# A change to a kernel

A Trainium2 kernel in raw Bass. Each change is traced through the code before it is run; then its result is given, and at the end why.

## The inputs

From the reference program:

~~~python
D_MODEL = 2048
BATCH = 1
SEQ = 256
DEPTH = 2
N_EVEN = (DEPTH + 1) // 2
N_ODD = DEPTH // 2
A_HEADS = 8
A_DK = 128
A_DV = 128
A_QK = A_HEADS * A_DK
A_WIDTH = A_HEADS * A_DV
B_HEADS = 8
B_DK = 128
B_DV = 128
B_QK = B_HEADS * B_DK
B_WIDTH = B_HEADS * B_DV
CONV_K = 4
CHUNK = 64
EVEN_IN = 2 * A_QK + 2 * A_WIDTH + 2 * B_QK + 2 * B_WIDTH + 2 * B_HEADS
EVEN_OUT = A_WIDTH + B_WIDTH
C_HEADS = 16
C_GROUPS = 4
C_HPG = C_HEADS // C_GROUPS
C_DK = 128
C_DV = 128
C_Q = C_HEADS * C_DK
C_KV = C_GROUPS * C_DK
CMP_LEN = 32
CMP_STRIDE = 16
SEL_BLOCK = 64
N_SEL = 8
WINDOW = 512
Q_BLOCK = 128
SEL_Q_BLOCK = 64
SEL_FORCE = 1e4
ODD_IN = C_Q + 6 * C_KV + 3 * C_HEADS
ODD_OUT = C_HEADS * C_DV
D_FF = -(-8 * D_MODEL // (3 * 256)) * 256
NORM_EPS = 1e-6
NEG_INF = -1e30
HEAD_DIM = 64
MIX_WIDTH = D_MODEL // 4
BRANCH_W = MIX_WIDTH // 2
N_HEADS = BRANCH_W // HEAD_DIM
N_IN_PARTS = 8
ROPE_THETA = 10000.0
DIL_PAIRS = ((128, 1), (512, 4), (2048, 16))
DIL_STEPS = 128
def setup_inputs(seed=0):
    out = dict(first_inputs(seed))
    for name, value in second_inputs(seed + 1).items():
        if name != "x":
            out[name + "_2"] = value
    return out
def setup_inputs(seed=0):
    import zlib
    import numpy as np
    out = dict(_drawn_inputs(seed))
    spreads = {}
    factors = {'norm_g_2': 8.0, 'diff_lam_2': 8.0, 'diff_subln_g_2': 50.02, 'final_norm_g_2': 8.061}
    for name, (base, spread) in spreads.items():
        noise = np.random.default_rng([zlib.crc32(name.encode()), seed]).standard_normal(out[name].shape)
        drawn = base * np.exp(spread * noise) if base else spread * noise
        out[name] = __import__('jax').numpy.asarray(drawn.astype(out[name].dtype))
    for name, factor in factors.items():
        out[name] = (out[name] * factor).astype(out[name].dtype)
    return out
~~~

## The kernel

This version passes the check below. Parts that the changes do not touch are left out, as marked.

~~~python
from contextlib import ExitStack
import numpy as np
import concourse.bass as bass
from concourse import mybir
F32 = mybir.dt.float32
F32R = mybir.dt.float32r
U32 = mybir.dt.uint32
ALU = mybir.AluOpType
ACTF = mybir.ActivationFunctionType
AX = mybir.AxisListType.X
D = 2048
NKT = 16
# ... lines 13 to 23 left out
def constants():
# ... lines 25 to 43 left out
    for i in range(2):
        nk = 128 * (i + 1)
# ... lines 46 to 75 left out
class Steps:
# ... lines 77 to 88 left out
    def of(self, *name):
        return self, self.at.get(name, 0)
    def last(self):
        return (self, self.n) if self.n else (None, 0)
# ... lines 93 to 97 left out
        self.now, self.turn, self.stamp, self.before = [None] * 8, [0] * 8, 0, {}
# ... lines 99 to 102 left out
        self.before[name], self.now[b], self.where[name] = self.now[b], name, b
# ... lines 104 to 106 left out
    def ap(self, *name):
        return self.aps[self.where[name]]
    def empty(self, steps, *name):
        up = steps.inc(*name)
        self.emptied[name] = steps.last()
        return up
# ... lines 113 to 118 left out
    def wait_ge(self, steps, n):
        if steps is None or isinstance(self.engine, Silent):
            return
        assert n > 0
        place = steps.place[n]
        if place > self.seen.get(id(steps.line), 0):
            self.seen[id(steps.line)] = place
            self.engine.wait_ge(steps.sem, n)
def bc(ap, n):
    return ap.unsqueeze(2).to_broadcast([ap.shape[0], ap.shape[1], n])
def rep(ap, n):
    return ap.unsqueeze(1).to_broadcast([ap.shape[0], n, ap.shape[1]])
def v3(ap, a):
    return ap.rearrange("p (a b) -> p a b", a=a)
# ... lines 133 to 145 left out
class Order:
# ... lines 147 to 154 left out
    def behind(self, n, step):
        yield from self.need(step)
        while self.slot < self.done[step] + n:
            yield
# ... lines 159 to 167 left out
def pause(n):
    for _ in range(n):
        yield
# ... lines 171 to 173 left out
def write_order(slots):
# ... lines 175 to 201 left out
    def cols(st, sink):
# ... lines 203 to 205 left out
        late = None
        for c, wd in enumerate(WIDTHS[st]):
            if wd < 64:
# ... lines 209 to 214 left out
                late = c
                continue
            elif c or st == 0:
                for k in range(0, NKT, 2):
# ... lines 219 to 224 left out
                    if late is not None:
# ... lines 226 to 228 left out
                        late = None
# ... lines 230 to 332 left out
        yield from pause(behind or (1 if k in LEFT[st][-4:] else 2))
# ... lines 334 to 383 left out
    def gdn():
# ... lines 385 to 391 left out
        for hf in range(2):
            for i in range(2):
                yield from need(("gates1",), ("cv_n", hf, 0), ("cv_n", hf, 1), ("cv_out", hf, 2, i))
                for name, n in (("gd_a", 2), ("gd_b", 1), ("gd_c", 1), ("gd_d", 1)):
                    put(name, hf, i)
                    yield from pause(n)
# ... lines 398 to 415 left out
    def hgrn(hf):
# ... lines 417 to 430 left out
        yield from pause(2)
        yield from need(*[("hg_v", 0, 1)] * hf)
        put("hg_g", hf)
        yield from pause(2)
        for l in range(7):
            put("hg_l", hf, l)
            yield from pause(2)
# ... lines 438 to 454 left out
    def compress():
        for part in range(2):
# ... lines 457 to 461 left out
            yield from pause(3)
# ... lines 463 to 468 left out
            yield from pause(2)
# ... lines 470 to 484 left out
    def scores(u, i):
        yield from need(("cm_o", 0), ("cm_o", 1), ("gt",))
        for g in (u, u + 2):
            yield from need(("n", 512 * g, i))
            yield from pause(i + (g < 3))
# ... lines 490 to 502 left out
    def sums(g, i, br):
        yield from o.behind(1, ("sm", g, i, br))
        put("sx", g, i, br)
    def values(u, i, brs):
        for n, (g, br) in enumerate((g, br) for g in (u, u + 2) for br in brs):
# ... lines 508 to 512 left out
            if (g, br) == (1, 2):
                yield from pause(2)
            if g < 2 and br == 2:
                yield from pause(i)
            yield from o.behind(2 + (g < 3), ("sm", g, i, br))
# ... lines 518 to 520 left out
    def setup(st, chunk, turned):
        yield from need(("z2", st, chunk, 0), ("z2", st, chunk, 1))
        if turned:
            for name in ("rope_c", "rope_s", "rope"):
                put(name, st, chunk)
                yield
        yield
        put("feat", st, chunk)
# ... lines 529 to 535 stand in the diff
        put("pl_x", br, 1, i)
    def plain(br, par, i):
        yield from o.behind(2, ("pl_x", br, par, i))
        put("pl_t", br, par, i)
        yield from need(("z2", 4, 2 * br + 1, 1))
        yield
        if br == 0:
            yield from pause(i)
        put("pl_o", br, par, i)
        yield
    def close(st, chunk, *parts):
        yield from need(("z2", st, chunk, 1))
        put("gate2", st, chunk)
        yield
        for i, made in enumerate(parts):
            yield from need(*made)
# ... lines 552 to 558 stand in the diff
        put("df_x", 2 * pair + 1, i)
    def diff(h, i):
        yield from o.behind(2, ("df_x", h, i))
        put("df_a", h, i)
        yield from pause(2)
        put("df_t", h, i)
        yield from need(("z2", 5, 1, 1))
        yield from pause(1 + h // 2)
        put("df_o", h, i)
        yield
    def close_diff():
        yield from need(*[("df_o", h, i) for h in range(4) for i in range(2)])
        put("y2d")
        yield from pause(2)
        put("y2n")
        yield
        put("y2g")
        put("silu")
# ... lines 577 to 583 stand in the diff
        put("st_x", 2 * pair + 1)
    def stick(h):
        yield from o.behind(4 - h + h // 2, ("st_x", h))
        put("st_l", h)
        yield
        put("st_m", h)
        yield from pause(2)
        put("st_a", h)
        yield
        put("st_w", h)
        yield from need(("z2", 5, 3, 1))
        yield
# ... lines 596 to 614 left out
          *[scores(u, i) for u in range(2) for i in range(2)],
          *[operand(2, k, *[("pv", k // 4, i, 2) for i in range(2)]) for k in range(0, 16, 2)])
    put("gb", 2)
    right(2)
    cross(2)
    ffn(3)
# ... lines 621 to 628 stand in the diff
    right(4)
# ... lines 630 to 637 stand in the diff
    right(5)
    cross(5)
    return o.steps
def weight_slots(A):
    slots = []
    def cols(w, n0, n1):
# ... lines 644 to 648 left out
    def rows(w, st):
        for k, hf in row_order(st):
            slots.append((w[128 * k:128 * k + 128, 1024 * hf:1024 * hf + 1024].unsqueeze(1), 1, 1024))
    def ffn(l):
# ... lines 653 to 655 left out
        rows(A["ffn_w_down"][l], 2 * l + 1)
    for w, table, out, l in (("ab_w_in", EVEN, "ab_w_out", 0), ("nsa_w_in", NSA, "nsa_w_out", 1)):
# ... lines 658 to 662 left out
        rows(A[out][0], 2 * l)
        ffn(l)
    for l in range(2):
        for c in PARTS2:
            cols(A["w_in_2"][l], 512 * c, 512 * c + 512)
        rows(A["w_out_2"][l], 4 + l)
    return slots
def build(nc, A, out):
    with ExitStack() as ctx:
# ... lines 672 to 683 left out
        WORK = sb("WORK", 10752)[:]
        big_at = -(-nc.sbuf_base // 32) * 32
        BIG = sb("BIG", 2 * CHUNKS_EVEN)[:]
# ... lines 687 to 703 left out
        banks = Banks([PS[:, i, :] for i in range(8)])
# ... lines 705 to 737 left out
        Y, LTM, S, U = KT, QT, w3(5120, 512, 4), KB
# ... lines 739 to 744 left out
        HX, HK, HQ, HA = (WORK[:, a:a + 1024] for a in (5632, 6656, 7680, 9472))
        HLN = [Z[:, :, 1024 + 512 * hf:1536 + 512 * hf] for hf in range(2)]
        HA4 = HA.rearrange("p (h i n) -> p h i n", h=4, i=2)
        def of_chunk(x, i):
            return v3(x, 4)[:, :, 128 * i:128 * i + 128]
# ... lines 750 to 774 left out
        NT = [[v3(BIG[:, SP0 + 4096 + 512 * j:SP0 + 4608 + 512 * j], 4),
               v3(BIG[:, SP0 + 2048 + 1024 * j:SP0 + 3072 + 1024 * j], 8)] for j in range(2)]
        NT_ORDER = (((0, 0), (0, 1), (2, 0), (2, 1), (0, 2), (2, 2)), ((1, 0), (1, 1), (1, 2), (3, 0), (3, 1), (3, 2)))
# ... lines 778 to 793 left out
        LC, CA, LTT = BIG[:, 4288:4672], BIG[:, 4672:5056], BIG[:, 5056:5184]
# ... lines 795 to 802 left out
        def rope_of(st, chunk):
# ... lines 804 to 810 left out
            def pair(ap):
# ... lines 812 to 824 left out
        def plain_of(br, par, i):
            u, nk = 2 * br + par, 128 * (i + 1)
            base = (WORK[:, 0:1536], WORK[:, 7168:8704], TB, BIG[:, 13696:15232])[u]
            s = 8 * (2 * u + i)
            return (v3(base[:, 512 * i:512 * i + 2 * nk], 2), base[:, 512 * i + 2 * nk:512 * i + 4 * nk],
                    ST2[:, s:s + 8], nk)
        def diff_of(h, i):
            nk = 128 * (i + 1)
            base = TB if h == 3 else WORK[:, 5120 + 1152 * h:6272 + 1152 * h]
            s = 8 * (2 * h + i)
            return (v3(base[:, 384 * i:384 * i + 2 * nk], 2), base[:, 384 * i + 2 * nk:384 * i + 3 * nk],
                    ST2[:, s:s + 8], nk)
# ... lines 837 to 850 left out
        home, before, held = [], [], [None] * (NW + NX)
# ... lines 852 to 866 left out
        p_mm, p_ut, p_gd, p_cv, p_hg, p_ns, p_b2 = (
            steps("s_pe_" + n, pe) for n in ("weights", "operand", "gdn", "conv", "hgrn", "nsa", "block2"))
        a_hi, a_ut, a_ff, a_z, a_nm, a_gd, a_cv, a_hg, a_og, a_ns, a_b2 = (
            steps("s_act_" + n, act) for n in ("weights", "operand", "ffn", "sink", "norm", "gdn", "conv", "hgrn",
                                               "gate", "nsa", "block2"))
        v_lo, v_ut, v_ff, v_nm, v_gd, v_cv, v_hg, v_og, v_ns, v_b2, v_rs = (
            steps("s_dve_" + n, dve) for n in ("weights", "operand", "ffn", "norm", "gdn", "conv", "hgrn",
                                               "gate", "nsa", "block2", "root"))
# ... lines 875 to 878 left out
        d_first, d_gain, d_const, d_gb, d_small, d_ntab, d_w1, d_tab2, d_out = (
# ... lines 880 to 895 left out
        def tensor(e):
# ... lines 897 to 1173 left out
            def hg_g(hf):
                for i in range(2):
                    b = take("hg", hf, i)
                    on.wait_ge(*a_hg.of("hq", hf, i))
                    on.wait_ge(*a_hg.of("k", hf))
                    for h in range(4):
                        x = e.matmul(b[:, 128 * h:128 * h + 128], of_chunk(HK, i)[:, h], of_chunk(HQ, i)[:, h],
                                     start=True, stop=True)
# ... lines 1182 to 1194 stand in the diff
            def hg_7(hf):
                b = take("h7", hf)
                on.wait_ge(*v_hg.of("up", hf, 7))
                for h in range(4):
                    x = e.matmul(b[:, 128 * h:128 * h + 128], of_chunk(HK, 0)[:, h], of_chunk(HQ, 1)[:, h],
# ... lines 1200 to 1244 left out
            def cm_o(part):
                b = take("cm_o", part)
                on.wait_ge(*v_ns.of("hc", part))
                on.wait_ge(*d_ntab.of("all"))
# ... lines 1249 to 1272 left out
            def sc(g, i, br):
# ... lines 1274 to 1282 left out
                nk = 128 * (i + 1)
                on.wait_ge(*a_ns.of("kt", g, br - 1))
                for hb in range(i + 1):
                    b = take("sc", g, i, br, hb)
                    for j, h in enumerate(range(2 * hb, 2 * hb + 2) if i else range(4)):
                        x = e.matmul(b[:, nk * j:nk * j + nk], Q[:, h], K[:, br - 1, 0:nk], start=True, stop=True)
                    x.then_inc(*p_ns.inc("sc", g, i, br, hb))
            @step
            def pt(g, i, br):
                P = nsa_p(g, i, br)
                n = 15 if br == 0 else 128
                on.wait_ge(*(v_ns.of("mc", g, i) if br == 0 else a_ns.of("ex", g, i, br, 3)))
                for kk in range(1 if br == 0 else i + 1):
                    b = take("pt", g, i, br, kk)
                    for h in range(4):
                        x = e.transpose(b[0:n, 128 * h:128 * h + 128], P[:, h, 128 * kk:128 * kk + n], ident)
                    x.then_inc(*p_ns.inc("pt", g, i, br, kk))
            @step
            def pv(g, i, br):
                T = NT[g % 2][i]
# ... lines 1303 to 1309 left out
                for h in range(4):
                    o = b[:, 128 * h:128 * h + 128]
                    if br == 0:
                        x = e.matmul(o, T[0:15, h], VC[0:15, g], start=True, stop=True)
                        continue
                    c = (3584, 4608)[br - 1] + 128 * g
                    for kk in range(kn):
                        x = e.matmul(o, T[:, 4 * kk + h], ZN[:, kk, c:c + 128], start=kk == 0, stop=kk == kn - 1)
                x.then_inc(*p_ns.inc("pv", g, i, br))
            @step
            def feat(st, chunk):
                for a in (0, 2):
# ... lines 1322 to 1330 left out
                    x.then_inc(*p_b2.inc("feat", st, chunk, a))
            @step
            def pl_s(br, i):
                nk = 128 * (i + 1)
                b = [take("pl_s", br, par, i) for par in range(2)]
                on.wait_ge(*a_b2.of("feat", 4, 2 * br, 2))
                for j in range(2):
                    for par in range(2):
                        q, k = qk_of(4, 2 * br, par + 2 * j)
                        x = e.matmul(b[par][:, nk * j:nk * j + nk], q[:, 128 * i:128 * i + 128], k[:, 0:nk],
                                     start=True, stop=True)
                        if j == 1:
                            x.then_inc(*p_b2.inc("pl_s", br, par, i))
            @step
            def pl_t(br, par, i):
                P, T, s, nk = plain_of(br, par, i)
                b = take("pl_t", br, par, i)
                on.wait_ge(*a_b2.of("pl_x", br, par, i, 1))
# ... lines 1349 to 1354 left out
            def pl_o(br, par, i):
                P, T, s, nk = plain_of(br, par, i)
# ... lines 1357 to 1367 left out
            def df_s(pair, i):
                nk = 128 * (i + 1)
                heads = (2 * pair, 2 * pair + 1)
                b = {h: take("df_s", h, i) for h in heads}
                on.wait_ge(*a_b2.of("feat", 5, 0, 2))
                for j in range(2):
                    for h in heads:
                        q, k = qk_of(5, 0, h, j)
                        x = e.matmul(b[h][:, nk * j:nk * j + nk], q[:, 128 * i:128 * i + 128], k[:, 0:nk],
                                     start=True, stop=True)
                        if j == 1:
                            x.then_inc(*p_b2.inc("df_s", h, i))
            @step
            def df_t(h, i):
                P, T, s, nk = diff_of(h, i)
# ... lines 1383 to 1388 left out
            def df_o(h, i):
                P, T, s, nk = diff_of(h, i)
# ... lines 1391 to 1442 left out
        def scalar(e):
# ... lines 1444 to 1716 left out
            def hg_q(hf):
                if hf:
                    on.wait_ge(*p_hg.of("s7", 0))
                for i in range(2):
                    on.wait_ge(*p_hg.of("q", hf, i))
                    e.activation(of_chunk(HQ, i), v3(banks.ap("hq", hf, i), 4),
                                 ACTF.Copy).then_inc(*banks.empty(a_hg, "hq", hf, i))
            @step
            def hg_k(hf):
                on.wait_ge(*v_hg.of("sp", hf))
                e.activation(HK, HK, ACTF.Exp, scale=-1.0).then_inc(*a_hg.inc("k", hf))
# ... lines 1728 to 1789 left out
            def sm(g, i, br):
                P = nsa_p(g, i, br)
                mx, ss, rs = nsa_st(g, i, br)
                if br == 0:
                    on.wait_ge(*v_ns.of("xm", g, i))
                    e.activation(P, P, ACTF.Exp).then_inc(*a_ns.inc("ex", g, i, br))
                    return
                on.wait_ge(*v_ns.of("mx", g, i, br))
                for h in range(4):
                    e.activation(P[:, h], P[:, h], ACTF.Exp, bias=mx[:, h:h + 1],
                                 accum_out=ss[:, h:h + 1]).then_inc(*a_ns.inc("ex", g, i, br, h))
            @step
            def pt(g, i, br):
                T = NT[g % 2][i]
                n = 15 if br == 0 else 128
                place = NT_ORDER[g % 2].index((g, br))
                if place:
                    last, b = NT_ORDER[g % 2][place - 1]
                    on.wait_ge(*p_ns.of("pv", last, i, b))
                else:
                    on.wait_ge(*p_ns.of("cm_h", 1))
                for kk in range(1 if br == 0 else i + 1):
                    on.wait_ge(*p_ns.of("pt", g, i, br, kk))
                    e.activation(T[0:n, 4 * kk:4 * kk + 4], v3(banks.ap("pt", g, i, br, kk)[0:n, :], 4),
                                 ACTF.Copy).then_inc(*banks.empty(a_ns, "pt", g, i, br, kk))
            @step
            def feat(st, chunk):
                dst = feature_of(st, chunk)
                for a in (0, 2):
                    on.wait_ge(*p_b2.of("feat", st, chunk, a))
                    e.activation(dst[:, a:a + 2], v3(banks.ap("feat", st, chunk, a), 2),
                                 ACTF.Copy).then_inc(*banks.empty(a_b2, "feat", st, chunk, a))
            @step
            def pl_x(br, par, i):
                P, T, s, nk = plain_of(br, par, i)
                on.wait_ge(*v_b2.of("pl_m", br, par, i))
                for j in range(2):
                    e.activation(P[:, j], P[:, j], ACTF.Exp, bias=s[:, j:j + 1],
                                 accum_out=s[:, 2 + j:3 + j]).then_inc(*a_b2.inc("pl_x", br, par, i, j))
            @step
            def pl_t(br, par, i):
                P, T, s, nk = plain_of(br, par, i)
                on.wait_ge(*p_b2.of("pl_t", br, par, i))
                e.activation(T, banks.ap("pl_t", br, par, i)[:, 0:256 * (i + 1)], ACTF.Copy).then_inc(*banks.empty(a_b2, "pl_t", br, par, i))
            @step
            def gate2(st, chunk):
                c = PARTS2.index(chunk)
                for i in range(2):
                    e.activation(gate2_of(chunk, i), banks.ap("acc", st, c, i)[:, 256:512], ACTF.Silu,
                                 scale=HR[:, i:i + 1]).then_inc(*banks.empty(a_b2, "acc", st, c, i))
                    a_b2.also("gate", st, chunk, i)
            @step
            def silu():
                e.activation(ST2[:, 80:81], one_b, ACTF.Silu).then_inc(*a_b2.inc("silu"))
            @step
            def lam():
                on.wait_ge(*v_b2.of("lam_s"))
                e.activation(LAMV[:, 2:4], LAMV[:, 0:2], ACTF.Exp).then_inc(*a_b2.inc("lam"))
            @step
            def df_x(h, i):
                P, T, s, nk = diff_of(h, i)
                on.wait_ge(*v_b2.of("df_m", h, i))
                for j in range(2):
                    e.activation(P[:, j], P[:, j], ACTF.Exp, bias=s[:, j:j + 1],
                                 accum_out=s[:, 2 + j:3 + j]).then_inc(*a_b2.inc("df_x", h, i, j))
            @step
            def df_t(h, i):
                P, T, s, nk = diff_of(h, i)
                on.wait_ge(*p_b2.of("df_t", h, i))
                e.activation(T, banks.ap("df_t", h, i)[:, 0:nk], ACTF.Copy).then_inc(*banks.empty(a_b2, "df_t", h, i))
            @step
            def df_o(h, i):
                P, T, s, nk = diff_of(h, i)
                on.wait_ge(*p_b2.of("df_o", h, i))
                on.wait_ge(*v_b2.of("df_r", h, i))
                e.activation(Y2[:, i, 64 * h:64 * h + 64], banks.ap("df_o", h, i)[:, 0:64], ACTF.Copy,
                             scale=s[:, 4:5]).then_inc(*banks.empty(a_b2, "df_o", h, i))
            @step
            def y2d():
                on.wait_ge(*a_b2.of("df_o", 3, 1))
                e.activation(v3(ROT[:, 256:768], 2), Y2[:, :, 0:256], ACTF.Square).then_inc(*a_b2.inc("sq"))
            @step
            def st_x(h):
                Zs, L = stick_of(h)
                on.wait_ge(*p_b2.of("st_z", h))
                b = banks.ap("st_z", h)[:, 0:384]
                e.activation(L, b, ACTF.Abs, scale=0.125).then_inc(*a_b2.inc("st_abs", h))
                e.activation(Zs, b, ACTF.Copy, scale=0.125).then_inc(*banks.empty(a_b2, "st_z", h))
                on.wait_ge(*a_b2.of("st_abs", h))
                e.activation(L, L, ACTF.Exp, scale=-1.0).then_inc(*a_b2.inc("st_e", h))
            @step
            def st_l(h):
                Zs, L = stick_of(h)
                on.wait_ge(*a_b2.of("st_e", h))
                e.activation(L, L, ACTF.Ln, bias=one_b).then_inc(*a_b2.inc("st_l", h))
            @step
            def st_a(h):
                Zs, L = stick_of(h)
                on.wait_ge(*v_b2.of("st_min", h))
                e.activation(L, Zs, ACTF.Exp).then_inc(*a_b2.inc("st_x", h))
            @step
            def fin_q(t, n):
                on.wait_ge(*h_of(6, t, n))
                on.wait_ge(*a_nm.last())
# ... lines 1894 to 1905 left out
        def vector(e):
# ... lines 1907 to 1914 left out
            def rstd(o, ss, n, gain, *key):
                e.tensor_scalar(o, ss, 1.0 / (n * gain * gain), EPS / (gain * gain), ALU.mult,
                                ALU.add).then_inc(*v_rs.inc("x", *key))
# ... lines 1918 to 1941 left out
            def uth(st, q, t):
                b = banks.ap("uth", st, q, t)
                on.wait_ge(*a_ut.of("uth", st, q, t, 3))
                for j in range(4):
                    kk, cs = 4 * q + j, slice(128 * t, 128 * t + 128)
# ... lines 1947 to 1967 left out
            def pre(st):
                for t in range(2):
                    on.wait_ge(*a_nm.of("sq", st, t, 3))
                e.tensor_reduce(HS2, v3(HSQ, 2), AX, ALU.add).then_inc(*v_nm.inc("ss", st))
                on.wait_ge(*v_nm.last())
                rstd(HR, HS2, D, 1.0, "pre", st)
            @step
            def nar_s(st, c):
# ... lines 1976 to 1978 left out
                e.tensor_tensor(S2, S2, v3(banks.ap("acc", st, c, 1)[:, 0:256], 2)[:, :, wd:2 * wd],
                                ALU.add).then_inc(*banks.empty(v_ut, "acc", st, c, 1))
# ... lines 1981 to 2005 left out
            def root(st, t):
                on.wait_ge(*a_nm.of("row", st, t, 3))
                e.tensor_reduce(MS2[:, t:t + 1], MSQ[:, 4 * t:4 * t + 4], AX, ALU.add).then_inc(*v_nm.inc("ss", st, t))
                on.wait_ge(*v_nm.last())
                rstd(MR[:, t:t + 1], MS2[:, t:t + 1], D, 1.0, "post", st, t)
            @step
            def tmp_n(st, t, n):
                hc = H[:, t, 512 * n:512 * n + 512]
                on.wait_ge(*(p_mm.of("n0", row_slots[5][-1]) if (st, t, n) == (5, 1, 2) else row_end(st, t, n // 2)))
                if st >= 4:
                    e.tensor_tensor(hc, banks.ap("row", st, t, n), hc, ALU.add).then_inc(*banks.empty(v_nm, "row", st, t, n))
# ... lines 2017 to 2033 left out
            def gates_x():
# ... lines 2035 to 2037 left out
                on.wait_ge(*v_gd.last())
                e.scalar_tensor_tensor(out=GAX, in0=GX, scalar=-1.0, in1=GX, op0=ALU.mult, op1=ALU.max).then_inc(*v_gd.inc("ax"))
            @step
            def gates_l():
# ... lines 2042 to 2044 left out
                e.tensor_scalar(GEB, GEB, 1.0, None, ALU.add).then_inc(*v_gd.inc("eb"))
# ... lines 2046 to 2048 left out
                e.scalar_tensor_tensor(out=GX, in0=GX, scalar=0.0, in1=GL1, op0=ALU.max, op1=ALU.add).then_inc(*v_gd.inc("sp"))
                on.wait_ge(*v_gd.of("sp"))
                e.tensor_tensor(LD, GX, rep(NEA, 2), ALU.mult).then_inc(*v_gd.inc("ld"))
            @step
            def cv_tap(hf, part, pr):
# ... lines 2054 to 2056 left out
                for j in range(2):
                    h = 2 * pr + j
                    ch = 8 * part + 4 * hf + h
                    for d in range(1, 4):
                        if d > 1:
                            on.wait_ge(*v_cv.last())
                        up = banks.empty(v_cv, "cv_tap", hf, part, pr) if (j, d) == (1, 3) else v_cv.inc("tap", hf, part, h, d)
                        e.scalar_tensor_tensor(out=f[:, h, d:256], in0=b[:, 256 * j:256 * j + 256 - d],
                                               scalar=CW[:, ch, 3 - d:4 - d], in1=f[:, h, d:256], op0=ALU.mult,
                                               op1=ALU.add).then_inc(*up)
            @step
            def cv_out(hf, part, t):
# ... lines 2069 to 2074 left out
                e.tensor_reduce(ss[:, 4 * t:4 * t + 4], ee[:, 2 * t:2 * t + 2].rearrange("p a (b c) -> p (a b) c", b=2),
                                AX, ALU.add).then_inc(*v_cv.inc("sum", hf, part, t))
# ... lines 2077 to 2092 left out
            def gd_c(hf, i):
                on.wait_ge(*a_gd.of("dec", hf, i))
                e.tensor_tensor(DEC, DEC, rep(PRE, 4), ALU.mult).then_inc(*v_gd.inc("dec", hf, i))
                on.wait_ge(*v_gd.last())
# ... lines 2097 to 2101 left out
            def gd_d(hf, i):
                on.wait_ge(*v_gd.of("qk", hf, i))
                e.tensor_tensor(LTM, LT, rep(BAND, 4), ALU.mult).then_inc(*v_gd.inc("m", hf, i))
                on.wait_ge(*v_gd.last())
                e.tensor_reduce(TRI, LTM.rearrange("p h (b c) -> p h c b", c=16), AX, ALU.add).then_inc(*v_gd.inc("tri", hf, i))
                on.wait_ge(*v_gd.last())
                e.tensor_tensor(INV, rep(EYE, 4), TRI, ALU.subtract).then_inc(*v_gd.inc("w", hf, i, 15))
# ... lines 2109 to 2119 left out
            def gd_e(hf, i):
# ... lines 2121 to 2124 left out
                on.wait_ge(*v_gd.last())
                e.transpose(XX[:, :, 0], XX[:, :, 1]).then_inc(*v_gd.inc("xT", hf, i, 4))
            @step
            def gd_y(hf, i, l):
                on.wait_ge(*p_gd.of("y", hf, i, l))
                e.tensor_tensor(Y, v3(banks.ap("y", hf, i, l), 4), rep(MKT[:, 128 * l - 512:128 * l - 384], 4),
                                ALU.mult).then_inc(*banks.empty(v_gd, "y", hf, i, l))
            @step
            def gd_x(hf, i, l):
# ... lines 2134 to 2136 left out
                if l < 5:
                    on.wait_ge(*v_gd.last())
# ... lines 2139 to 2151 left out
            def og_q(a, hf):
                for i in range(2):
                    o3, g3, e3 = og_cols(a, hf, i)
                    on.wait_ge(*a_og.of("sq", a, hf, i))
                    e.tensor_reduce(OSS[a][hf][:, 4 * i:4 * i + 4], e3, AX, ALU.add).then_inc(*v_og.inc("sum", a, hf, i))
# ... lines 2157 to 2171 left out
            def hg_d(hf):
                x, k = v3(HX, 2), v3(HK, 2)
# ... lines 2174 to 2176 left out
                e.scalar_tensor_tensor(out=k, in0=x, scalar=0.0, in1=HLN[hf], op0=ALU.max, op1=ALU.add).then_inc(*v_hg.inc("sp", hf))
                on.wait_ge(*v_hg.last())
# ... lines 2179 to 2183 left out
            def hg_g(hf):
                if hf:
                    on.wait_ge(*p_hg.of("v", 0, 1))
                for i in range(2):
                    on.wait_ge(*p_hg.of("g", hf, i))
                    e.tensor_tensor(HA4[:, :, i], v3(banks.ap("hg", hf, i), 4), rep(ident, 4),
                                    ALU.mult).then_inc(*banks.empty(v_hg, "hg", hf, i))
                on.wait_ge(*a_hg.of("f", hf))
                e.tensor_tensor(HQ, HQ, HX, ALU.mult).then_inc(*v_hg.inc("up", hf, 0))
                on.wait_ge(*v_hg.of("lf", hf))
# ... lines 2194 to 2200 stand in the diff
                    early, late = sides(spans(hf, l), 1)
                    k, q = sides(HK, m)[0], sides(HQ, m)[1]
                    e.tensor_tensor(k, k, late.to_broadcast(list(k.shape)), ALU.mult).then_inc(*v_hg.inc("kl", hf, l))
                    e.tensor_tensor(q, q, early.to_broadcast(list(q.shape)), ALU.mult).then_inc(*v_hg.inc("up", hf, l + 1))
                else:
                    span = spans(hf, 6).rearrange("p (h i s) -> p h i s", h=4, i=2)
                    k, q = of_chunk(HK, 0)[:, :, 0:64], of_chunk(HQ, 1)[:, :, 64:128]
# ... lines 2208 to 2213 left out
                a = HA.rearrange("p (u b s m) -> p u b s m", u=8, s=2, m=m)[0:rows, :, :, 1]
                e.copy_predicated(a, sides(MK[:, 128 * l:128 * l + 128], m)[1][0:rows].unsqueeze(1).to_broadcast(list(a.shape)).bitcast(U32),
                                  banks.ap("hl", hf, l)[0:rows].rearrange("p (u b m) -> p u b m", u=8, m=m)).then_inc(
# ... lines 2217 to 2220 left out
            def cm_b(part):
                on.wait_ge(*a_ns.of("cm_t", part, 1))
                on.wait_ge(*d_small.of("all"))
                if part:
                    on.wait_ge(*p_ns.of("cm_h", 0))
                for j in range(0, 15, 2):
                    e.tensor_tensor(BLK[:, :, j].rearrange("p l g -> p g l"), CT[:, :, 16 * j:16 * j + 32], rep(POS[:, part], 4),
                                    ALU.add).then_inc(*v_ns.inc("blk", part, j))
            @step
            def cm_g(part):
                on.wait_ge(*a_ns.of("he", part))
                e.tensor_scalar(HE, HE, 1.0, None, ALU.add).then_inc(*v_ns.inc("he1", part))
                on.wait_ge(*v_ns.last())
                e.reciprocal(HE, HE).then_inc(*v_ns.inc("sig", part))
                on.wait_ge(*v_ns.last())
# ... lines 2236 to 2240 left out
            def gt():
                on.wait_ge(*a_ns.of("gt"))
                e.tensor_scalar(GT, GT, 1.0, None, ALU.add).then_inc(*v_ns.inc("gt1"))
                on.wait_ge(*v_ns.last())
                e.reciprocal(GT, GT).then_inc(*v_ns.inc("gt"))
            @step
            def sc(g, i, br):
                P = nsa_b(g, i, br)
# ... lines 2249 to 2261 left out
                on.wait_ge(*d_small.of("all"))
                on.wait_ge(*d_ntab.of("all"))
                if br == 0:
                    on.wait_ge(*p_ns.of("sc", g, i, br, 0))
                    e.scalar_tensor_tensor(out=P[:, 0:60], in0=DC[:, i], scalar=4.0 ** -g,
                                           in1=banks.ap("sc", g, i, br, 0)[:, 0:60], op0=ALU.mult,
                                           op1=ALU.add).then_inc(*banks.empty(v_ns, "sc", g, i, br, 0))
                    return
                for hb in range(i + 1):
                    dd = DB[:, 512 * i + 512 * hb:512 * i + 512 * hb + 512]
                    on.wait_ge(*p_ns.of("sc", g, i, br, hb))
                    e.scalar_tensor_tensor(out=P[:, 512 * hb:512 * hb + 512], in0=dd, scalar=4.0 ** -g,
                                           in1=banks.ap("sc", g, i, br, hb), op0=ALU.mult,
                                           op1=ALU.add).then_inc(*banks.empty(v_ns, "sc", g, i, br, hb))
            @step
            def sm(g, i, br):
                P = nsa_p(g, i, br)
                mx, ss, rs = nsa_st(g, i, br)
                on.wait_ge(*v_ns.of("sc", g, i, br, 0 if br == 0 else i))
                if br == 0:
                    e.tensor_reduce(mx, P, AX, ALU.max).then_inc(*v_ns.inc("mx", g, i, br))
                    on.wait_ge(*v_ns.last())
                    e.tensor_tensor(P, P, bc(mx, 15), ALU.subtract).then_inc(*v_ns.inc("xm", g, i))
                else:
                    e.tensor_reduce(mx, P, AX, ALU.max, negate=True).then_inc(*v_ns.inc("mx", g, i, br))
            @step
            def sx(g, i, br):
                P = nsa_b(g, i, br)
                mx, ss, rs = nsa_st(g, i, br)
                if br == 0:
                    on.wait_ge(*a_ns.of("ex", g, i, br))
                    e.tensor_reduce(ss, nsa_p(g, i, br), AX, ALU.add).then_inc(*v_ns.inc("ss", g, i))
                    on.wait_ge(*v_ns.last())
                    e.tensor_tensor(P[:, 0:60], P[:, 0:60], MC[:, i], ALU.mult).then_inc(*v_ns.inc("mc", g, i))
# ... lines 2296 to 2299 left out
                on.wait_ge(*v_ns.last())
                e.tensor_tensor(rs, rs, gv, ALU.mult).then_inc(*v_ns.inc("r", g, i, br))
            @step
            def pv(g, i, br):
# ... lines 2304 to 2312 left out
                for h in range(4):
                    up = banks.empty(v_ns, "pv", g, i, br) if h == 3 else v_ns.inc("pv", g, i, br, h)
                    e.scalar_tensor_tensor(out=O[:, h], in0=b[:, h], scalar=rs[:, h:h + 1], in1=O[:, h],
                                           op0=ALU.mult, op1=ALU.add).then_inc(*up)
            @step
            def rope_c(st, chunk):
                wide, pair, x, rc, rs, cos, sin = rope_of(st, chunk)
                on.wait_ge(*d_tab2.of("all"))
# ... lines 2321 to 2323 left out
            def rope_s(st, chunk):
                wide, pair, x, rc, rs, cos, sin = rope_of(st, chunk)
                e.tensor_tensor(wide(rs), wide(x), sin, ALU.mult).then_inc(*v_b2.inc("xs", st, chunk))
            @step
            def rope(st, chunk):
                wide, pair, x, rc, rs, cos, sin = rope_of(st, chunk)
                (x1, x2), (c1, c2), (s1, s2) = pair(x), pair(rc), pair(rs)
                on.wait_ge(*v_b2.of("xs", st, chunk))
                for t in range(2):
                    for y, a, b, op in ((x1, c1, s2, ALU.subtract), (x2, c2, s1, ALU.add)):
                        if st == 4:
                            e.tensor_tensor(y[:, t], a[:, t], b[:, t], op).then_inc(*v_b2.inc("rope", st, chunk, t, y is x2))
                            continue
                        for s in range(2):
                            yv = y[:, t, 8 * s:8 * s + 8].rearrange("p (j h) d -> p j h d", j=2)
                            av, bv = (x[:, t, 8 * s:8 * s + 8].rearrange("p (h j) d -> p j h d", j=2) for x in (a, b))
# ... lines 2340 to 2353 stand in the diff
                P, T, s, nk = plain_of(br, par, i)
                on.wait_ge(*a_b2.of("pl_x", br, par, i, 1))
                e.reciprocal(s[:, 4:6], s[:, 2:4]).then_inc(*v_b2.inc("pl_r", br, par, i))
            @step
            def pl_o(br, par, i):
                P, T, s, nk = plain_of(br, par, i)
                y = Y2[:, i, 256 * br:256 * br + 256].rearrange("p (a b) -> p a b", a=2)[:, :, 64 * par:64 * par + 64]
                on.wait_ge(*p_b2.of("pl_o", br, par, i))
# ... lines 2362 to 2365 left out
            def y2(st, br, i):
                y = Y2[:, i, 256 * br:256 * br + 256]
                on.wait_ge(*a_b2.of("gate", st, 2 * br + 1, i))
# ... lines 2369 to 2371 left out
            def st_o(h):
                c = 1536 + 256 + 64 * h
                on.wait_ge(*a_b2.of("gate", 5, 3, 1))
                on.wait_ge(*p_b2.of("st_o", h))
# ... lines 2376 to 2378 left out
            def lam():
                l = LAM.rearrange("p (g a b) -> p g a b", g=2, a=2)
                pr = v3(Y2[:, 0, 0:64], 2)
                on.wait_ge(*d_tab2.of("all"))
                e.tensor_tensor(pr, l[:, :, 0], l[:, :, 1], ALU.mult).then_inc(*v_b2.inc("lam_p"))
                on.wait_ge(*v_b2.last())
                e.tensor_reduce(LAMV[:, 0:2], pr, AX, ALU.add).then_inc(*v_b2.inc("lam_s"))
                on.wait_ge(*a_b2.of("lam"))
                e.tensor_tensor(LAMV[:, 4:5], LAMV[:, 3:4], LAMV[:, 2:3], ALU.subtract).then_inc(*v_b2.inc("lam_d"))
# ... lines 2388 to 2400 stand in the diff
                P, T, s, nk = diff_of(h, i)
                on.wait_ge(*a_b2.of("df_x", h, i, 1))
                on.wait_ge(*v_b2.of("lam"))
                e.reciprocal(s[:, 4:6], s[:, 2:4]).then_inc(*v_b2.inc("df_r", h, i))
                on.wait_ge(*v_b2.last())
                e.scalar_tensor_tensor(out=s[:, 6:7], in0=s[:, 5:6], scalar=LAMV[:, 5:6], in1=s[:, 2:3], op0=ALU.mult,
                                       op1=ALU.mult).then_inc(*v_b2.inc("df_c", h, i))
                on.wait_ge(*v_b2.last())
                e.scalar_tensor_tensor(out=P[:, 0], in0=P[:, 1], scalar=s[:, 6:7], in1=P[:, 0], op0=ALU.mult,
                                       op1=ALU.add).then_inc(*v_b2.inc("df_a", h, i))
            @step
            def y2d():
                ss = ST2[:, 64:72]
                on.wait_ge(*a_b2.of("sq"))
                e.tensor_reduce(ss, v3(ROT[:, 256:768], 8), AX, ALU.add).then_inc(*v_b2.inc("ss"))
                on.wait_ge(*v_b2.last())
# ... lines 2417 to 2431 left out
            def st_m(h):
                Zs, L = stick_of(h)
                on.wait_ge(*a_b2.of("st_l", h))
                e.scalar_tensor_tensor(out=L, in0=Zs, scalar=0.0, in1=L, op0=ALU.max, op1=ALU.add).then_inc(*v_b2.inc("st_sp", h))
            @step
            def st_a(h):
                Zs, L = stick_of(h)
                on.wait_ge(*p_b2.of("st_a", h))
                e.tensor_tensor(Zs, Zs, banks.ap("st_a", h)[:, 0:384], ALU.subtract).then_inc(*banks.empty(v_b2, "st_a", h))
                on.wait_ge(*v_b2.last())
# ... lines 2442 to 2450 left out
            def fin_r(t):
                for n in range(4):
                    on.wait_ge(*a_nm.of("sq", 6, t, n))
                e.tensor_reduce(HS2[:, t:t + 1], HSQ[:, 4 * t:4 * t + 4], AX, ALU.add).then_inc(*v_nm.inc("ss", 6, t))
                on.wait_ge(*v_nm.last())
# ... lines 2456 to 2465 left out
        def gpsimd(e):
# ... lines 2467 to 2505 left out
            def tables_n():
# ... lines 2507 to 2510 left out
                e.dma_start(DB, A["c_db"]).then_inc(*d_ntab.inc("all"))
            @step
            def tables_s():
# ... lines 2514 to 2516 left out
                e.dma_start(SM[:, 320:440], A["c_mc"]).then_inc(*d_small.inc("all"))
                e.memset(HP, 0.0).then_inc(*g_ns.inc("hp"))
                e.tensor_tensor(SEL, ident[:, 0:60], ident[:, 64:124], ALU.add).then_inc(*g_ns.inc("sel"))
# ... lines 2520 to 2524 left out
            def cm_b(part):
                on.wait_ge(*a_ns.of("cm_t", part, 1))
                on.wait_ge(*d_small.of("all"))
                if part:
                    on.wait_ge(*p_ns.of("cm_h", 0))
                for j in range(1, 15, 2):
                    e.tensor_tensor(BLK[:, :, j].rearrange("p l g -> p g l"), CT[:, :, 16 * j:16 * j + 32], rep(POS[:, part], 4),
                                    ALU.add).then_inc(*g_ns.inc("blk", part, j))
            @step
            def tables_2():
                stream_made(4)
                for dst, name in ((RT, "c_r32"), (RT16, "c_r16"), (LC, "c_lc"), (CA, "c_ca"), (LTT, "c_lt")):
                    e.dma_start(dst, A[name]).then_inc(*d_tab2.inc(name))
                e.dma_start(SLN, A["diff_subln_g_2"][0].partition_broadcast(128)).then_inc(*d_tab2.inc("sln"))
                e.dma_start(LAM, A["diff_lam_2"][0].rearrange("a b -> (a b)").partition_broadcast(128)).then_inc(*d_tab2.inc("all"))
                on.wait_ge(*d_tab2.of("all"))
                e.tensor_scalar(SUFI, LTT, -1.0, 1.0, ALU.mult, ALU.add).then_inc(*g_b2.inc("sufi"))
            @step
            def gate2(st, chunk):
                if (st, chunk) == (5, 1):
                    for i in range(2):
                        g = v3(gate2_of(chunk, i), 4)
                        on.wait_ge(*a_b2.of("gate", st, chunk, i))
                        e.tensor_tensor(g, g, rep(SLN, 4), ALU.mult).then_inc(*g_b2.inc("gate", i))
# ... lines 2549 to 2638 left out
~~~

## The check

Each version is built for the chip and then run in the instruction-level simulator with its race detector on. The run must end, and the outputs must be finite and agree with the reference within bounds. A version can fail by a data race, a semaphore race, a deadlock, NaN or inf, wrong values, a read of memory that it has not written, or a refusal by the build. The simulator fills memory that was never written with NaN and refuses most reads of bytes that still belong to an earlier tile.

## Change 1, to the kernel above

~~~diff
--- before.py
+++ after.py
@@ -529,7 +529,7 @@
         yield
     def plain_scores(br, i):
         yield from need(("feat", 4, 2 * br))
-        yield from pause(1 + 2 * i)
+        yield from pause(3 - 2 * i)
         put("pl_s", br, i)
         put("pl_x", br, 0, i)
         yield
@@ -552,7 +552,7 @@
             put("y2", st, chunk // 2, i)
     def diff_scores(pair, i):
         yield from need(("feat", 5, 0))
-        yield from pause(1 + 4 * pair + 2 * i)
+        yield from pause(3 + 4 * pair - 2 * i)
         put("df_s", pair, i)
         put("df_x", 2 * pair, i)
         yield
@@ -577,7 +577,7 @@
         yield
     def stick_scores(pair):
         yield from need(("feat", 5, 2))
-        yield from pause(1 + 2 * pair)
+        yield from pause(3 + 2 * pair)
         put("st_z", pair)
         put("st_x", 2 * pair)
         yield
@@ -621,8 +621,8 @@
     put("gb", 4)
     sink2 = {st: lambda c, t, st=st: put("z2", st, PARTS2[c], t) for st in (4, 5)}
     mixer(4, sink2[4], setup(4, 0, True), setup(4, 2, True),
-          *[plain_scores(br, i) for br in range(2) for i in range(2)],
-          *[plain(br, par, i) for br in range(2) for i in range(2) for par in range(2)],
+          *[plain_scores(br, i) for br in range(2) for i in (1, 0)],
+          *[plain(br, par, i) for br in range(2) for i in (1, 0) for par in range(2)],
           *[close(4, 2 * br + 1, *[[("pl_o", br, par, i) for par in range(2)] for i in range(2)])
             for br in range(2)],
           *[operand(4, k, *[("y2", 4, k // 2, i) for i in range(2)], behind=2 - k // 2) for k in (0, 2)])
@@ -630,8 +630,8 @@
     cross(4)
     put("lam")
     mixer(5, sink2[5], setup(5, 0, True), setup(5, 2, False),
-          *[diff_scores(pair, i) for pair in range(2) for i in range(2)],
-          *[diff(h, i) for h in range(4) for i in range(2)],
+          *[diff_scores(pair, i) for pair in range(2) for i in (1, 0)],
+          *[diff(h, i) for h in range(4) for i in (1, 0)],
           *[stick_scores(pair) for pair in range(2)], *[stick(h) for h in range(4)],
           close(5, 1), close_diff(), close(5, 3),
           operand(5, 0, ("y2g",), behind=2), operand(5, 2, *[("st_o", h) for h in range(4)]))
@@ -1182,13 +1182,18 @@
                     x.then_inc(*p_hg.inc("g", hf, i))
             @step
             def hg_l(hf, l):
-                rows = 96 if l > 4 else 128
+                rows = 64 if l == 6 else 128
                 b = take("hl", hf, l)
                 on.wait_ge(*v_hg.of("up", hf, l))
                 for h in range(4):
                     for i in range(2):
                         late = sides(of_chunk(HQ, i)[:, h], 2 ** l)[1]
                         o = b[0:rows, 128 * h + 64 * i:128 * h + 64 * i + 64].rearrange("p (b m) -> p b m", m=2 ** l)
+                        if l == 5:
+                            for u in range(2):
+                                k = slice(64 * u, 64 * u + 32)
+                                x = e.matmul(o[k, u], of_chunk(HK, i)[:, h, k], late[:, u], start=True, stop=True)
+                            continue
                         x = e.matmul(o, of_chunk(HK, i)[:, h, 0:rows], late, start=True, stop=True)
                 x.then_inc(*p_hg.inc("s", hf, l))
             @step
@@ -2194,7 +2199,7 @@
                 longer(hf, 1)
             @step
             def hg_l(hf, l):
-                m, rows = 2 ** l, 96 if l > 4 else 128
+                m, rows = 2 ** l, {5: 96, 6: 64}.get(l, 128)
                 on.wait_ge(*p_hg.of("s", hf, l))
                 on.wait_ge(*(v_hg.of("t", hf, l) if l else v_hg.of("up", hf, 0)))
                 if l < 6:
@@ -2340,14 +2345,18 @@
                             e.tensor_tensor(yv, av, bv, op).then_inc(*v_b2.inc("rope", st, chunk, t, y is x2, s))
                 v_b2.also("rope", st, chunk)
             @step
+            def pl_s(br, i):
+                on.wait_ge(*d_tab2.of("all"))
+                for par in range(2):
+                    P, T, s, nk = plain_of(br, par, i)
+                    on.wait_ge(*p_b2.of("pl_s", br, par, i))
+                    e.scalar_tensor_tensor(out=P, in0=v3(banks.ap("pl_s", br, par, i)[:, 0:2 * nk], 2), scalar=0.125,
+                                           in1=rep((LC, CA)[br][:, 128 * i:128 * i + nk], 2), op0=ALU.mult,
+                                           op1=ALU.add).then_inc(*banks.empty(v_b2, "pl_s", br, par, i))
+            @step
             def pl_x(br, par, i):
                 P, T, s, nk = plain_of(br, par, i)
-                on.wait_ge(*d_tab2.of("all"))
-                on.wait_ge(*p_b2.of("pl_s", br, par, i))
-                e.scalar_tensor_tensor(out=P, in0=v3(banks.ap("pl_s", br, par, i)[:, 0:2 * nk], 2), scalar=0.125,
-                                       in1=rep((LC, CA)[br][:, 128 * i:128 * i + nk], 2), op0=ALU.mult,
-                                       op1=ALU.add).then_inc(*banks.empty(v_b2, "pl_s", br, par, i))
-                on.wait_ge(*v_b2.last())
+                on.wait_ge(*v_b2.of("pl_s", br, par, i))
                 e.tensor_reduce(s[:, 0:2], P, AX, ALU.max, negate=True).then_inc(*v_b2.inc("pl_m", br, par, i))
             @step
             def pl_t(br, par, i):
@@ -2388,13 +2397,17 @@
                 on.wait_ge(*v_b2.last())
                 e.tensor_scalar(LAMV[:, 5:6], LAMV[:, 4:5], -LAMBDA, None, ALU.add).then_inc(*v_b2.inc("lam"))
             @step
+            def df_s(pair, i):
+                for h in (2 * pair, 2 * pair + 1):
+                    P, T, s, nk = diff_of(h, i)
+                    on.wait_ge(*p_b2.of("df_s", h, i))
+                    e.scalar_tensor_tensor(out=P, in0=v3(banks.ap("df_s", h, i)[:, 0:2 * nk], 2), scalar=32 ** -0.5,
+                                           in1=rep(CA[:, 128 * i:128 * i + nk], 2), op0=ALU.mult,
+                                           op1=ALU.add).then_inc(*banks.empty(v_b2, "df_s", h, i))
+            @step
             def df_x(h, i):
                 P, T, s, nk = diff_of(h, i)
-                on.wait_ge(*p_b2.of("df_s", h, i))
-                e.scalar_tensor_tensor(out=P, in0=v3(banks.ap("df_s", h, i)[:, 0:2 * nk], 2), scalar=32 ** -0.5,
-                                       in1=rep(CA[:, 128 * i:128 * i + nk], 2), op0=ALU.mult,
-                                       op1=ALU.add).then_inc(*banks.empty(v_b2, "df_s", h, i))
-                on.wait_ge(*v_b2.last())
+                on.wait_ge(*v_b2.of("df_s", h, i))
                 e.tensor_reduce(s[:, 0:2], P, AX, ALU.max, negate=True).then_inc(*v_b2.inc("df_m", h, i))
             @step
             def df_a(h, i):
~~~

### Trace

1. Hunks in order.
- `plain_scores`: pause becomes `3 - 2 * i`, so i=1 gets 1 and i=0 gets 3.
- `diff_scores`: pause becomes `3 + 4 * pair - 2 * i`. Pair 1 gets 5 for i=1 and 7 for i=0.
- `stick_scores`: pause is two slots longer.
- Mixer 4: `plain_scores` and `plain` are listed with i in (1, 0).
- Mixer 5: `diff_scores` and `diff` are listed with i in (1, 0).
- Tensor `hg_l`: rows are 64 for l=6 and otherwise 128. For l=5 it issues two 32x32 products per (h, i) in bank "hl".
- Vector `hg_l`: rows are 96 for l=5 and 64 for l=6.
- Vector `pl_s` and `df_s` are new and take over the PSUM evacuation. `pl_x` and `df_x` keep the max only. The names on `v_b2` stay ("pl_s", br, par, i) and ("df_s", h, i).

2. Tensor `hg_l`, l=5. `o` is b[0:128, 64 columns] viewed as [128, 2, 32], and `late` is [128, 2, 32]. For u=0, k is 0:32, the output is partitions 0:32 of block 0, the stationary operand is 32 columns of HK, and the moving operand is `late[:, 0]`, 32 columns. For u=1, k is 64:96 and the output starts at partition 64. Starts 0 and 64 are both allowed column tile positions in the Trainium skill's TensorE page, and contraction stays on 128 partitions. The last product is (h, i, u) = (3, 1, 1), and `x.then_inc` hangs on it. The same page says matmuls complete in program order, so one increment covers all 16. Each product has `start=True` and nothing accumulates later, so clearing bits destroys no data.

3. Does the vector side take something unwritten at l=5? It reads partitions 0:96, while 32:64 and the off-diagonal blocks were not written for this take. `copy_predicated` copies only where MK is nonzero. The products kept are the early rows of a 64-block against its own late columns: rows 0:32 with block 0 and rows 64:96 with block 1. The old rows=96 code computed more than that. The MK fill is in left-out lines, but a level mask of this meaning selects exactly the written blocks. The unselected words are old bank contents and are not copied.

4. For l=6, m=64 and the block is 128 wide, so the early rows are 0:64 and the late columns 64:128. The matmul has M=64 and writes b[0:64]; the vector step reads b[0:64] and updates HA rows 0:64. The neighbouring line `k, q = of_chunk(HK, 0)[:, :, 0:64], ...` is unchanged. The shapes agree.

5. Vector `pl_s`. It waits `d_tab2`, then per par waits `p_b2.of("pl_s", br, par, i)`, reads one PSUM input and an SBUF table, and writes P. The increment comes from `banks.empty(v_b2, "pl_s", br, par, i)`. `pl_x` waits `v_b2.of("pl_s", br, par, i)`, the name just incremented, so the read of P is ordered. `d_tab2` was removed from `pl_x`, but the only table read moved with its wait.

6. Do P regions collide under the new i order? For u=0, i=0 uses columns 0:512 and i=1 uses 512:1536 of WORK. The ST2 slices are 8*(2u+i), all different. Par 1 is now written one slot earlier, in WORK[:, 7168:8704] or BIG[:, 13696:15232]. Tensor `pl_s` is still waited on first. Which older use touched those bytes is in left-out lines, so only that much is shown.

7. Can the two-bank evacuation lock up? Tensor `pl_s` takes both banks and issues four matmuls depending on `a_b2` feat only, plus whatever `take` waits for. Vector needs both results in the same step. A lock needs a bank whose emptying step lies after this one; the choice in `take` is left out, and nothing printed shows such a case.

8. `df_s`: for pair 1, i=1, h is 2 then 3. P is `TB` for h=3 and WORK[:, 7424:8576] for h=2; i=0 uses 0:384 and i=1 uses 384:1152 of the base. These are disjoint. `df_x` waits `v_b2.of("df_s", h, i)`. `df_a` still waits `a_b2.of("df_x", h, i, 1)` and its lines are untouched.

9. Now the consumers that named the last trip of the old order. `close` asks for both `pl_o` of each i, so its scheduling does not depend on order. `close_diff` asks for all eight `df_o`, which places the `y2d` step after them, but that is only issue order. The engine's own wait must be checked. Scalar `y2d` reads:
`on.wait_ge(*a_b2.of("df_o", 3, 1))`
`e.activation(v3(ROT[:, 256:768], 2), Y2[:, :, 0:256], ACTF.Square)`.
It reads both i and all four heads of Y2. Those bytes are written by scalar `df_o`: `Y2[:, i, 64 * h:64 * h + 64]`, incrementing `a_b2` through `banks.empty`.

10. Which `df_o` increments last now? Old order: diff_scores(1, 0) paused 5 and (1, 1) paused 7, so `df_o(3, 1)` came last and its count covered all eight. New order: (1, 1) pauses 5 and (1, 0) pauses 7. With feat done at slot T, `df_x(2, 1)` goes at T+5, `df_x(3, 1)` at T+6, `df_x(2, 0)` at T+7 and `df_x(3, 0)` at T+8. Every `diff` then adds the same delays for h=2 and 3, so `df_o(3, 1)` precedes `df_o(2, 0)` and `df_o(3, 0)`.

11. Could the gate `need(("z2", 5, 1, 1))` restore the old order? If it holds all generators, they resume in one slot, those of h=2 and 3 pause by `1 + h // 2` = 2, and put in list order; the list now has diff(3, 1) before diff(3, 0). So `df_o(3, 0)` still follows. If `df_o(3, 1)` is count N on `a_b2`, then `df_o(3, 0)` is at least N+1, while `y2d` waits only for N.

12. Does anything else order the write of Y2[:, 0, 192:256] before the Square? Both run on ScalarE. Its queue starts in order, but the Trainium skill's VectorE page reports that a same-engine read after write without a semaphore is read stale, ScalarE's accumulator case included, and the code waits on its own semaphore for this very reason. A later own-semaphore wait, such as the `st_abs` wait in `st_x`, would cover it only if `st_x` were issued between `df_o(3, 0)` and `y2d`. `close_diff` puts `y2d` as soon as the last `df_o` is put, leaving little room. The left-out `Order` lines fix the exact slot, and a stick step landing there is the one remaining escape.

13. Other consumers: vector `y2d` waits `a_b2.of("sq")`, after the Square, so it inherits the fault and adds none. The stick pauses touch only positions, and `st_x`, `st_l`, `st_m` and `st_a` carry their own named waits.

14. Weighing. The `hg_l` trimming and the split evacuations close on their waits and masks. The reversed i order leaves `y2d` waiting for `df_o(3, 1)`, which is no longer the last write of Y2 it reads. The forecast is an unordered write and read of Y2 on ScalarE, reported by the race detector ahead of any value difference.

Verdict before the run: it fails with a data race (chance of passing: 8 in 100).

### Result

The version failed with a data race.

~~~text
RaceCondition: Single-core race (core 0)
READ(BIG) without proper synchronization with prior op WRITE(BIG) which is Activation instruction #1707, but this READ is only synchronized with Activation instructions through #1706.
Prior Instruction I-5618 : ACT Activation wait:S[s_dve_block2]>=100 out=[dt.float32@BIG_set+10688:[[16416, 128], [1, 64]]] in=[dt.float32@PS_set+2560:[[4096, 128], [1, 64]], 0, dt.float32@SM_set+116:[[512, 128], [1, 1]], 0] func=ActivationFunctionType.Copy  update:S[s_act_block2]++1
Current Instruction I-5620 : ACT Activation wait:S[s_act_block2]>=86 out=[dt.float32@BIG_set+5440:[[16416, 128], [1, 512]]] in=[dt.float32@BIG_set+10496:[[16416, 128], [512, 2], [1, 256]], 0, 1, 0] func=ActivationFunctionType.Square  update:S[s_act_block2]++1
~~~

## Trying a fix

Steps 9 to 12 found this fault. Instruction #1707 is `df_o(3, 0)`: 10688 is 10496 + 192, so i=0, h=3 of Y2. The Square waits for 86, covering only #1706. The repair must cover every earlier `df_o`; `a_b2.last()` does so whatever the order.

~~~diff
--- before.py
+++ after.py
@@ -1872,5 +1872,5 @@
             @step
             def y2d():
-                on.wait_ge(*a_b2.of("df_o", 3, 1))
+                on.wait_ge(*a_b2.last())
                 e.activation(v3(ROT[:, 256:768], 2), Y2[:, :, 0:256], ACTF.Square).then_inc(*a_b2.inc("sq"))
             @step
~~~

`close_diff` puts `y2d` only after all eight `df_o`, so the last count on ScalarE's own semaphore covers every write of Y2 that the Square reads. The wait names only earlier increments of the same engine, so it should add no deadlock and no count changes. The remaining risk is a later fault hidden by this one, likely in the stick steps or the left-out buffer reuse that could still name the old last i. That weighs modestly. Chance of passing: 83 in 100.

The patched version passed the check.

The run confirms that the new wait orders the Square after every write of Y2 that it reads; the patched version was not run on a chip. It is a cure and keeps the whole change. `last()` would also wait for any other block-2 ScalarE step issued in between. "covering only #1706" is false: the message says "through #1706". The buffer reuse that the forecast named as a risk lies in left-out lines.

## Why change 1 failed

The deciding rule is that a semaphore wait covers only increments up to its value, and issue order on ScalarE or VectorE does not replace it. The message states the first part; the VectorE page supports the second. In the original kernel, `range(2)` put `df_o(3, 1)` last, so its count covered all eight writes.

Harm on a chip is unclear. The page measured stale same-engine reads for a ScalarE accumulator output and for DVE. Here the Square reaches those columns after 192 elements, about 160 ns at 0.833 ns each, while the ScalarE page gives an overlap of about 93 ns. Not run.

The trace in hindsight. Steps 9 to 12 decided it: the consumer that named the old last trip, the reversed list, and the lack of any other own-semaphore wait that covers the last write.

Step 10 is partly false: "so `df_o(3, 1)` precedes `df_o(2, 0)`". Once `need(("z2", 5, 1, 1))` releases the generators together, as step 11 considers, list order puts diff(2, 0) before diff(3, 1). The message agrees: the first Activation that the wait leaves uncovered is `df_o(3, 0)`, so `df_o(2, 0)` came earlier.

The result settles step 12's escape: no stick wait covered the write. Steps 3, 6 and 7 rested on left-out lines (the MK fill, older users of the bytes, `take`); the patched version keeps those changes and passes in the simulator, which bears them out together but tests none alone. No second fault showed.

To carry over. When a change alters the order in which a loop's steps are issued, look for every wait that names the old last trip as a stand-in for all of them, including waits by the same engine on its own semaphore.
